# A change to a kernel

A Trainium2 kernel in raw Bass. Each change is traced through the code before it is run; then its result is given, and at the end why.

## The inputs

From the reference program:

~~~python
D_MODEL = 1024
BATCH = 1
SEQ = 1024
DEPTH = 1
DEC_BATCH = 8
DEC_SEQ = 8
PAST_LEN = 1024
PAGE_SIZE = 128
N_META = 16
HEAD_DIM = 64
N_HEADS_A = 8
N_HEADS_B = 8
N_IDX_HEADS = 8
IDX_DIM = 64
TOP_K_MAX = 256
Q_BLOCK = 128
ROPE_THETA = 10000.0
D_FF = 2816
CONV_W = 3
RMS_EPS = 1e-6
WIDTH_A = N_HEADS_A * HEAD_DIM
WIDTH_B = N_HEADS_B * HEAD_DIM
SPLIT_SIZES = (WIDTH_A, WIDTH_A, WIDTH_A, N_IDX_HEADS * IDX_DIM, IDX_DIM, N_IDX_HEADS,
               WIDTH_B, WIDTH_B, WIDTH_B, D_MODEL, D_MODEL)
IN_WIDTH = sum(SPLIT_SIZES)
kernel_name = 'hybrid_dsa_stickbreaking_convffn_step'
_drawn_inputs = setup_inputs
def setup_inputs(seed: int = 0) -> dict:
    key = jax.random.key(seed)
    ks = jax.random.split(key, 24)
    n_pages = PAST_LEN // PAGE_SIZE
    n_phys = (DEC_BATCH * n_pages * 5) // 4
    nrm = lambda k, shape, scale: jax.random.normal(k, shape, jnp.float32) * scale
    page_table = jax.random.permutation(ks[8], n_phys)[:DEC_BATCH * n_pages]
    page_table = page_table.reshape(DEC_BATCH, n_pages).astype(jnp.int32)
    return {
        'x_prompt': nrm(ks[0], (BATCH, SEQ, D_MODEL), 1.0),
        'x_sample': nrm(ks[1], (DEC_BATCH, DEC_SEQ, D_MODEL), 1.0),
        'cache_k_a': nrm(ks[2], (DEPTH, n_phys, PAGE_SIZE, N_HEADS_A, HEAD_DIM), 1.0),
        'cache_v_a': nrm(ks[3], (DEPTH, n_phys, PAGE_SIZE, N_HEADS_A, HEAD_DIM), 1.0),
        'cache_k_idx': nrm(ks[4], (DEPTH, n_phys, PAGE_SIZE, IDX_DIM), 1.0),
        'cache_k_b': nrm(ks[5], (DEPTH, n_phys, PAGE_SIZE, N_HEADS_B, HEAD_DIM), 1.0),
        'cache_v_b': nrm(ks[6], (DEPTH, n_phys, PAGE_SIZE, N_HEADS_B, HEAD_DIM), 1.0),
        'state_conv': nrm(ks[7], (DEPTH, DEC_BATCH, CONV_W - 1, D_FF), 1.0),
        'page_table': page_table,
        'meta_tokens': nrm(ks[9], (N_META, D_MODEL), 1.0),
        'g_attn': 1.0 + nrm(ks[10], (DEPTH, D_MODEL), 0.02),
        'w_in': nrm(ks[11], (DEPTH, D_MODEL, IN_WIDTH), D_MODEL ** -0.5),
        'w_branch_a': nrm(ks[12], (DEPTH, WIDTH_A, D_MODEL), WIDTH_A ** -0.5),
        'w_branch_b': nrm(ks[13], (DEPTH, WIDTH_B, D_MODEL), WIDTH_B ** -0.5),
        'w_o': nrm(ks[14], (DEPTH, D_MODEL, D_MODEL), D_MODEL ** -0.5),
        'g_ffn': 1.0 + nrm(ks[15], (DEPTH, D_MODEL), 0.02),
        'w_up': nrm(ks[16], (DEPTH, D_MODEL, 2 * D_FF), D_MODEL ** -0.5),
        'conv_w': nrm(ks[17], (DEPTH, CONV_W, D_FF), CONV_W ** -0.5),
        'conv_b': nrm(ks[18], (DEPTH, D_FF), 0.02),
        'w_down': nrm(ks[19], (DEPTH, D_FF, D_MODEL), D_FF ** -0.5),
        'g_final': 1.0 + nrm(ks[20], (D_MODEL,), 0.02),
    }
def setup_inputs(seed=0):
    import zlib
    import numpy as np
    out = dict(_drawn_inputs(seed))
    spreads = {}
    factors = {'g_attn': 2.88, 'g_ffn': 2.851, 'conv_b': 5.402, 'g_final': 2.923}
    for name, (base, spread) in spreads.items():
        noise = np.random.default_rng([zlib.crc32(name.encode()), seed]).standard_normal(out[name].shape)
        drawn = base * np.exp(spread * noise) if base else spread * noise
        out[name] = jnp.asarray(drawn.astype(out[name].dtype))
    for name, factor in factors.items():
        out[name] = (out[name] * factor).astype(out[name].dtype)
    return out
~~~

## The kernel

This version passes the check below. Parts that the changes do not touch are left out, as marked.

~~~python
from contextlib import ExitStack, contextmanager
import numpy as np
import concourse.bass as bass
import concourse.mybir as mybir
F32 = mybir.dt.float32
F32R = mybir.dt.float32r
BF16 = mybir.dt.bfloat16
I32 = mybir.dt.int32
ALU = mybir.AluOpType
ACT = mybir.ActivationFunctionType
AX = mybir.AxisListType
P = 128
D = 1024
KC = D // P
META = 16
SEQ = 1024
NP_ROWS = META + SEQ
NB, NQ = 8, 8
# ... lines 19 to 29 left out
NT = (NP_ROWS + P - 1) // P
ROWS = NT * P
TAIL = NP_ROWS - (NT - 1) * P
S_AT = 64
S_ROW = (NT - 1) * P + S_AT
PACKED = NP_ROWS + NB * NQ
# ... lines 36 to 39 left out
O_KB, O_VB, O_GA, O_GB = O_QB + WB, O_QB + 2 * WB, O_QB + 3 * WB, O_QB + 3 * WB + D
IN_W = O_GB + D
# ... lines 42 to 45 left out
    def __init__(self, sem, n=0):
        self.sem, self.n = sem, n
    def up(self, k=1):
        self.n += k
        return self.n
def tile_rows(t):
    return P if t < NT - 1 else TAIL
def key_width(t):
    return min((t + 1) * P, NP_ROWS)
def packed(tiles):
    at, places = 0, {}
    for t in tiles:
        places[t] = at
        at += key_width(t)
# ... lines 60 to 66 stand in the diff
        return nc.alloc_semaphore(f"{tag}_{name}")
    square = sb("square", [P, D])
    gain = sb("gain", [P, D])
    var = sb("var", [P, NT])
    root = sb("root", [P, NT])
    r0 = sb("r0", [P, NT])
    r1 = sb("r1", [P, NT])
# ... lines 74 to 130 stand in the diff
                dve.wait_ge(newton, n + 2)
                dve.tensor_tensor(r1[:, a:b], r0[:, a:b], r0[:, a:b], ALU.mult).then_inc(newton, 1)
                dve.wait_ge(newton, n + 3)
                dve.scalar_tensor_tensor(root[:, a:b], r1[:, a:b], -0.5, var[:, a:b], ALU.mult,
                                         ALU.mult).then_inc(newton, 1)
                dve.wait_ge(newton, n + 4)
                dve.scalar_tensor_tensor(rstd[:, a:b], root[:, a:b], 1.5, r0[:, a:b], ALU.add,
                                         ALU.mult).then_inc(newton, 1)
                dve.wait_ge(newton, n + 5)
            dve.wait_ge(gain_in, 16)
            for t in range(NT + 1):
                for g, (first, _) in enumerate(GROUPS):
                    if t == first:
                        invert_root(g)
                if t < NT:
                    if t >= 2:
                        dve.wait_ge(turns, t - 1)
                    dve.scalar_tensor_tensor(xn[:, t % 2, :], x_all[:, t, :], rstd[:, t:t + 1], gain[:], ALU.mult,
                                             ALU.mult).then_inc(normed, 1)
                if t >= 1:
# ... lines 151 to 162 stand in the diff
                    pe.wait_ge(lo_out, t - 1)
                for c in range(KC):
                    ins = pe.transpose(turned[t % 2][:, c, :], xn[:, t % 2, c * P:(c + 1) * P],
                                       ident[:])
                ins.then_inc(turns, 1)
INDEX_PAIR = [(O_QI, 320, 320), (O_QI + 320, 264, 256)]
HEAD_PAIRS = [[(O_QA, 512, 512), (O_VA, 512, 0)], [(O_KA, 512, 512), (O_QB, 512, 0)]]
PLAIN0, PLAIN_PAIRS = O_KB, 3
def projections(nc, ctx, tag, w_in, cos, sin, hi, lo, w_raw, raw_in, done, proj, head, plain_pairs, behind, selection, load_ahead, load_between=None):
    def sb(name, shape, dt=F32):
        return ctx.enter_context(nc.sbuf_tensor(f"{tag}_{name}", shape, dt))
    def sem(name):
        return nc.alloc_semaphore(f"{tag}_{name}")
# ... lines 176 to 209 left out
    with nc.Block() as block:
# ... lines 211 to 240 left out
        def _(act):
# ... lines 242 to 248 left out
            def body(k, two, following):
                for s in range(2):
                    width, turned = two[s][1:]
                    for t in range(NT):
                        v = NT * s + t
                        if not turned:
# ... lines 255 to 257 left out
                            act.activation(staged[v % RING][:, 0:width], acc[v % RING][:, 0:width],
                                           ACT.Copy).then_inc(evacuated[v % RING], 1)
# ... lines 260 to 319 left out
        def _(pe):
            def body(k, two, following):
                for s in range(2):
                    width = two[s][1]
                    pe.wait_ge(lo_made, 2 * k + s + 1)
                    for t in range(NT):
                        v = NT * s + t
                        if not (is_first(k) and v < RING):
                            pe.wait_ge(evacuated[v % RING], 3 * k + v // RING)
                        at = slice(t * P, (t + 1) * P)
                        out = acc[v % RING][:, 0:width]
                        for c in range(KC):
                            pe.matmul(out, hi[:, c, at], w_hi[s][:, c, 0:width], start=c == 0, stop=False)
                            pe.matmul(out, hi[:, c, at], w_lo[s][:, c, 0:width], start=False, stop=False)
                            ins = pe.matmul(out, lo[:, c, at], w_hi[s][:, c, 0:width], start=False, stop=c == KC - 1)
                        ins.then_inc(products, 1)
            pairs(pe, body)
class Steps:
    def __init__(self, sem, per, unit=1):
        self.sem, self.per, self.unit = sem, per, unit
# ... lines 340 to 348 left out
    for (steps, _, _), value in zip(waits, values):
# ... lines 350 to 367 left out
        at = (2 * u + s) * PAGES + j
# ... lines 369 to 371 left out
class PromptRows:
    def __init__(self, nc, ctx, proj):
        def sb(name, shape):
            return ctx.enter_context(nc.sbuf_tensor(f"pi_{name}", shape, F32))
        self.tiled = proj.rearrange("(t p) n -> p t n", p=P)
        self.q, self.k, self.w = sb("q_rows", [P, NT, P]), sb("k_rows", [P, NT, 2, HD]), sb("w_in_rows", [P, NT, HEADS])
        self.keys_in, self.weights_in, self.rows_in = (nc.alloc_semaphore(f"pi_{n}")
# ... lines 379 to 384 left out
    def load_queries(self, sp, i):
        sp.dma_start(self.q[:], self.tiled[:, :, bass.ds(O_QI + P * i, P)]).then_inc(self.rows_in, 16)
def sample_index(nc, ctx, proj, loads, rows, sel16, later, ident, scores_out):
    def sb(name, shape, dt=F32):
        return ctx.enter_context(nc.sbuf_tensor(f"si_{name}", shape, dt))
    def sem(name):
        return nc.alloc_semaphore(f"si_{name}")
# ... lines 392 to 401 left out
    turned = [ctx.enter_context(nc.psum_tensor(f"si_turned{i}", [P, 512], F32)) for i in range(3)]
    dots = [ctx.enter_context(nc.psum_tensor(f"si_dots{i}", [P, 512], F32)) for i in range(NC)]
    sums = [ctx.enter_context(nc.psum_tensor(f"si_sums{i}", [2 * NQ, 512], F32)) for i in range(2)]
    rows_in, weights_in, padded, stored = sem("rows_in"), sem("weights_in"), sem("padded"), sem("stored")
    weights_set, turns, turned_out, dotted, relued, summed, sums_out = (
        sem(x) for x in ("weights_set", "turns", "turned_out", "dotted", "relued", "summed", "sums_out"))
# ... lines 408 to 412 left out
    with nc.Block() as block:
        @block.sync
        def _(sp):
            for h in range(HEADS):
                for s in range(2):
                    with nc.allow_non_contiguous_dma(reason="32 numbers"):
                        sp.dma_start(w_rows[s * HQ + h * NQ:s * HQ + (h + 1) * NQ, :],
                                     sample_rows[:, O_WI + h:O_WI + h + 1]
                                     .rearrange("(u s q) a -> s q (u a)", s=2, q=NQ)[s]).then_inc(weights_in, 16)
            rows.load(sp)
            for n in range(6 * PAGES, NB * PAGES):
                loads.load(sp, n)
            sp.wait_ge(padded, NU)
            for u in range(NU):
                sp.wait_ge(sums_out, NC * (u + 1))
                sp.dma_start(scores_out[2 * NQ * u:2 * NQ * (u + 1), :], total[u][:]).then_inc(stored, 16)
            sp.wait_ge(stored, 16 * NU)
        @block.gpsimd
        def _(pool):
            for u in range(NU):
                pool.memset(total[u][:, SK:NP_ROWS], LEAST).then_inc(padded, 1)
        @block.tensor
        def _(pe):
            def turn(u):
# ... lines 437 to 442 left out
                if u == 0:
                    pe.wait_ge(rows_in, ROWS_IN)
                pe.transpose(turned[2][:, 0:NQ], new_keys[:, 2 * u:2 * u + 2, :].rearrange("p s d -> p (s d)"),
                             ident[0:NQ, 0:NQ])
                pe.transpose(turned[2][:, P:P + HQ], q_rows[:, 2 * u:2 * u + 2, :].rearrange("p s d -> p (s d)"),
                             ident[0:HQ, 0:HQ]).then_inc(turns, 1)
# ... lines 449 to 477 left out
        def _(act):
            for h in range(HEADS):
                act.dma_start(q_rows[h * NQ:(h + 1) * NQ, :, :], sample_rows[:, O_QI + h * HD:O_QI + (h + 1) * HD]
                              .rearrange("(s q) d -> q s d", q=NQ)).then_inc(rows_in, 16)
            act.dma_start(new_keys[:], sample_rows[:, O_KI:O_KI + HD]
                          .rearrange("(s q) d -> q s d", q=NQ)).then_inc(rows_in, 16)
            def empty(u):
# ... lines 485 to 490 left out
                act.activation(q_t[u % 2][:], turned[2][:, P:P + HQ], ACT.Copy, scale=HD ** -0.5).then_inc(turned_out, 1)
# ... lines 492 to 506 left out
        def _(dve):
            dve.wait_ge(weights_in, WEIGHTS_IN)
            for u in range(NU):
                ins = dve.tensor_scalar(weigh[u][:], sel16[:], w_rows[:, u:u + 1], HEADS ** -0.5, ALU.mult, ALU.mult)
            ins.then_inc(weights_set, 1)
            for u in range(NU):
                for c, (a, n) in enumerate(CH):
                    v = NC * u + c
                    dve.wait_ge(summed, v + 1)
                    if c < NC - 1:
                        dve.tensor_copy(total[u][:, a:a + n], sums[v % 2][:, 0:n]).then_inc(sums_out, 1)
                    else:
                        dve.tensor_copy(total[u][:, a:PAST], sums[v % 2][:, 0:PAST - a])
                        dve.tensor_tensor(total[u][:, PAST:SK], sums[v % 2][:, PAST - a:n], later[:],
                                          ALU.add).then_inc(sums_out, 1)
FULL_T = 2
INDEX_TILES = list(range(FULL_T, NT))
SCORE_AT, SCORES_W = packed(INDEX_TILES)
def prompt_index(nc, ctx, rows, sample_scores, ident, scores):
    def sb(name, shape, dt=F32):
        return ctx.enter_context(nc.sbuf_tensor(f"pi_{name}", shape, dt))
    def sem(name):
        return nc.alloc_semaphore(f"pi_{name}")
# ... lines 530 to 533 left out
    GROUPS = [(0, 4), (4, 4), (8, 1)]
# ... lines 535 to 539 left out
    turned = [ctx.enter_context(nc.psum_tensor(f"pi_turned{i}", [P, 4, P], F32)) for i in range(2)]
    dots = [ctx.enter_context(nc.psum_tensor(f"pi_dots{i}", [P, 512], F32)) for i in range(RING)]
    keys_in, weights_in, rows_in = rows.keys_in, rows.weights_in, rows.rows_in
# ... lines 543 to 545 left out
    turns = Steps(sem("turns"), len(GROUPS))
    q_out = Steps(sem("q_out"), len(GROUPS))
# ... lines 548 to 550 left out
    with nc.Block() as block:
        @block.sync
        def _(sp):
            for i in range(1, PAIRS):
                sp.wait_ge(turns.sem, turns.at(i, -1))
                rows.load_queries(sp, i)
            sp.wait_ge(zeroed, 1)
            sp.dma_start(scores[S_AT:P, SCORE_AT[NT - 1]:SCORES_W], sample_scores).then_inc(samples_in, 16)
            sp.wait_ge(samples_in, 16)
        @block.gpsimd
        def _(pool):
            pool.memset(scores[:], 0.0).then_inc(zeroed, 1)
            pool.wait_ge(added.sem, added.at(PAIRS - 1, NU - 1))
            for t in INDEX_TILES:
                r = tile_rows(t)
                at = scores[0:r, SCORE_AT[t] + t * P:SCORE_AT[t] + t * P + r]
                ins = pool.affine_select(out=at, in_=at, compare_op=ALU.is_ge, fill=LEAST, base=0,
                                         pattern=[[-1, r]], channel_multiplier=1)
            ins.then_inc(selected, 1)
            pool.wait_ge(selected, 1)
        @block.tensor
        def _(pe):
# ... lines 573 to 580 left out
            pe.wait_ge(keys_out, len(GROUPS))
            with pe.Fori(0, PAIRS) as i:
                pe.wait_ge(rows_in, 16 * i + 16)
                for g, (t0, n) in enumerate(GROUPS):
                    pe.wait_ge(q_out.sem, q_out.at(i, last_user(g, 2, len(GROUPS))))
# ... lines 586 to 596 left out
        def _(act):
            for x in (q_out, relued):
                x.credit(act)
            for g, (t0, n) in enumerate(GROUPS):
                act.wait_ge(keys_turned, g + 1)
                act.activation(k_t[:, t0 * P:(t0 + n) * P], dots[g][:, 0:n * P], ACT.Copy).then_inc(keys_out, 1)
            with act.Fori(0, PAIRS) as i:
                act.wait_ge(dotted.sem, dotted.at(i, -1))
                for g, (t0, n) in enumerate(GROUPS):
                    act.wait_ge(turns.sem, turns.at(i, g))
                    act.activation(q_t[:, t0 * P:(t0 + n) * P], turned[g % 2][:, 0:n, :], ACT.Copy,
                                   scale=HD ** -0.5).then_inc(q_out.sem, 1)
                for c, (u, hh, t, a, n) in enumerate(DOTS):
                    act.wait_ge(dotted.sem, dotted.at(i, c))
                    if a == 0:
                        act.wait_ge(added.sem, added.at(i, last_user(u, NR, NU)))
                    r = tile_rows(t)
                    act.activation(relu[u % NR][0:r, a:a + n], dots[c % RING][0:r, 0:n],
                                   ACT.Relu).then_inc(relued.sem, 1)
        @block.vector
        def _(dve):
            added.credit(dve)
            dve.wait_ge(weights_in, 16)
            dve.tensor_scalar(w_rows[:], w_in_rows[:], HEADS ** -0.5, None, ALU.mult).then_inc(scaled, 1)
            dve.wait_ge(scaled, 1)
            dve.wait_ge(zeroed, 1)
            last = [max(c for c, d in enumerate(DOTS) if d[0] == u) for u in range(NU)]
            with dve.Fori(0, PAIRS) as i:
                for u, (t, hh) in enumerate(UNITS):
                    r, w = tile_rows(t), key_width(t)
                    dve.wait_ge(relued.sem, relued.at(i, last[u]))
                    dve.wait_ge(added.sem, added.at(i, u - 1 if hh else u + 1 - NU))
                    total = scores[0:r, SCORE_AT[t]:SCORE_AT[t] + w]
                    dve.scalar_tensor_tensor(total, relu[u % NR][0:r, 0:w], w_rows[0:r, t, bass.ds(2 * i + hh, 1)],
                                             total, ALU.mult, ALU.add).then_inc(added.sem, 1)
class Bisection:
# ... lines 633 to 636 left out
    def __init__(self, nc, ctx, scores):
        n = len(INDEX_TILES)
        self.flags = ctx.enter_context(nc.sbuf_tensor("bi_flags", [P, SCORES_W], BF16))
        def sb(name, dt=F32):
            return ctx.enter_context(nc.sbuf_tensor(f"bi_{name}", [P, n], dt))
# ... lines 642 to 695 left out
class Selection:
# ... lines 697 to 699 left out
    def __init__(self, nc, ctx, search, spare):
# ... lines 701 to 703 left out
        self.low_half, self.high_half, self.carry = (
            ctx.enter_context(nc.sbuf_tensor(f"tk_{n}", [P, len(INDEX_TILES)], I32))
            for n in ("low_half", "high_half", "carry"))
        self.halves, self.ended, self.causal = (nc.alloc_semaphore(f"tk_{n}") for n in ("halves", "ended", "causal"))
    def place_first(self, nc, ctx):
        self.first = ctx.enter_context(nc.sbuf_tensor("tk_first", [P, FULL_T, FULL_T * P], BF16))
# ... lines 710 to 742 left out
        ins = self.search.count_tile(dve, j, ALU.is_le)
# ... lines 744 to 776 left out
def stick(nc, ctx, proj, ident, q_rows, k_rows, qk_in, selection, sample_mask, load_ahead, out_t):
    def sb(name, shape, dt=F32):
        return ctx.enter_context(nc.sbuf_tensor(f"st_{name}", shape, dt))
    def sem(name):
        return nc.alloc_semaphore(f"st_{name}")
# ... lines 782 to 801 left out
    O_GROUPS = [(0, 4), (4, 8), (8, NT)]
# ... lines 803 to 812 left out
    turned = [ctx.enter_context(nc.psum_tensor(f"st_turned{b}", [P, 4, P], F32)) for b in range(NTB)]
# ... lines 814 to 818 left out
        sem(x) for x in ("made", "taken", "scanned", "weighed", "turns", "turns_out", "used", "o_out"))
# ... lines 820 to 822 left out
    with nc.Block() as block:
# ... lines 824 to 847 left out
        def _(pool):
            pool.memset(forbidden[:], 0.0).then_inc(mask_made, 1)
            pool.wait_ge(mask_made, 1)
            pool.affine_select(out=forbidden[:], in_=forbidden[:], compare_op=ALU.is_gt, fill=NEG, base=0,
                               pattern=[[-1, P]], channel_multiplier=1).then_inc(mask_made, 1)
            pool.tensor_copy(spread_one[:], ident[:]).then_inc(mask_made, 1)
            selection.allow_all(pool)
            for g in range(NG):
                r, w = tile_rows(g % NT), key_width(g % NT)
                for hh in range(2):
                    pool.wait_ge(scanned, 2 * g + hh + 1)
                    x = prob[g % R][hh][0:r, 0:w - 1]
                    pool.tensor_tensor(x, x, rest[g % R][hh][0:r, 1:w], ALU.mult).then_inc(weighed, 1)
        @block.tensor
        def _(pe):
# ... lines 863 to 904 left out
            def use(g):
# ... lines 906 to 911 left out
                first, last = O_GROUPS[group_of[t]]
# ... lines 913 to 980 left out
        def _(dve):
            def evacuate(i, k):
                first, last = O_GROUPS[k]
# ... lines 984 to 1001 left out
def sparse(nc, ctx, proj, ident, q_rows, k_rows, rows_in, selection, out_t, loads):
    def sb(name, shape, dt=F32):
        return ctx.enter_context(nc.sbuf_tensor(f"sp_{name}", shape, dt))
    def sem(name):
        return nc.alloc_semaphore(f"sp_{name}")
# ... lines 1007 to 1022 left out
    turned = [ctx.enter_context(nc.psum_tensor(f"sp_turned{b}", [P, 4, P], F32)) for b in range(NTB)]
# ... lines 1024 to 1042 left out
    with nc.Block() as block:
        @block.sync
        def _(sp):
            stored.credit(sp)
            def load_rows(i):
# ... lines 1048 to 1206 left out
class SampleLoads:
# ... lines 1208 to 1214 left out
    def __init__(self, nc, ctx, proj, caches, pages, sample_mask):
        def sb(name, shape, dt=F32):
            return ctx.enter_context(nc.sbuf_tensor(f"sa_{name}", shape, dt, side="right"))
        def sem(name):
            return nc.alloc_semaphore(f"sa_{name}")
# ... lines 1220 to 1228 left out
        self.numbers_in, self.rows_in, self.masks_in = sem("numbers_in"), sem("rows_in"), sem("masks_in")
# ... lines 1230 to 1233 left out
    def load_rows(self, sp, b):
# ... lines 1235 to 1262 left out
def sample_attn(nc, ctx, loads, own2, spread, mine, strict, forbid, ident, out_ts, next_weights, next_place, next_in):
    def sb(name, shape, dt=F32):
        return ctx.enter_context(nc.sbuf_tensor(f"sa_{name}", shape, dt))
    def sem(name):
        return nc.alloc_semaphore(f"sa_{name}")
# ... lines 1268 to 1272 left out
    rows_in, masks_in, keys_in, values_in = loads.rows_in, loads.masks_in, loads.keys_in, loads.values_in
# ... lines 1274 to 1286 left out
    turned = [ctx.enter_context(nc.psum_tensor(f"sa_turned{k}", [P, 512], F32)) for k in range(2)]
# ... lines 1288 to 1308 left out
    with nc.Block() as block:
# ... lines 1310 to 1338 left out
        def _(pool):
            for s in range(2):
                for b in range(2):
                    pool.memset(q_t[b][s][:], 0.0)
                ins = pool.memset(prob_t[s][:], 0.0)
            ins.then_inc(zeroed, 1)
            pool.wait_ge(rows_in, loads.ROWS_IN)
            for b in range(2):
                for i in range(NB // 2):
                    ins = pool.tensor_tensor(q_wide[b][:, i, :, :], q_rows[b][:, i:i + 1, :].to_broadcast([P, 2, HD]),
                                             own2[:, :, None].to_broadcast([P, 2, HD]), ALU.mult)
                ins.then_inc(widened, 1)
            for u in range(NU):
                b = u % 2
                pool.wait_ge(powered, u + 1)
                if u:
                    pool.wait_ge(new_turned, u)
                pool.tensor_tensor(prob_new[:], prob[b][:, None, PAST:SK].to_broadcast([P, NB, NQ]),
                                   mine[:, u // 2, :, None].to_broadcast([P, NB, NQ]), ALU.mult).then_inc(new_spread, 1)
# ... lines 1358 to 1546 left out
        def _(dve):
# ... lines 1548 to 1582 left out
            def subtract(u):
# ... lines 1584 to 1590 left out
            def keep_own(u):
# ... lines 1592 to 1594 left out
                of = z[u % 2][:, 0, 0:P].rearrange("p (a d) -> p a d", a=2)
# ... lines 1596 to 1630 left out
def merge(nc, ctx, proj, out_ts, w_in, hi, lo, x_all, ident, w_o, w_o_in):
    def sb(name, shape, dt=F32):
        return ctx.enter_context(nc.sbuf_tensor(f"me_{name}", shape, dt))
    def sem(name):
        return nc.alloc_semaphore(f"me_{name}")
# ... lines 1636 to 1640 left out
    turned = ctx.enter_context(nc.psum_tensor("me_turned", [P, KC, P], F32))
# ... lines 1642 to 1646 left out
    turns, hi_out, lo_out = sem("turns"), sem("hi_out"), sem("lo_out")
    def o_raw(t):
        return x_all[:, (t - 1) % NT, :].rearrange("p (a n) -> p a n", a=2 * PAIRS)
    with nc.Block() as block:
# ... lines 1651 to 1678 left out
        def _(pool):
            pool.wait_ge(w_lo_made, NT - 1)
            pool.memset(o_raw(NT - 1)[:, :, TAIL:S_AT], 0.0).then_inc(cleared, 1)
        @block.tensor
        def _(pe):
            def turn(t):
                pe.wait_ge(merged, t + 1)
                if t:
                    pe.wait_ge(lo_out, t)
# ... lines 1688 to 1711 left out
        def _(act):
            def split_o(t):
# ... lines 1714 to 1718 left out
                act.activation(o_hi[t % 2][:], o_raw(t), ACT.Copy).then_inc(o_hi_made, 1)
# ... lines 1720 to 1723 left out
            for c in range(2 * PAIRS):
                act.wait_ge(w_in[c], 16)
                act.activation(w_hi[:, c, :], x_all[:, c, :], ACT.Copy).then_inc(w_hi_made, 1)
# ... lines 1727 to 1729 left out
            for t in range(NT):
# ... lines 1731 to 1733 left out
                act.activation(hi[:, :, t * P:(t + 1) * P], turned[:], ACT.Copy).then_inc(hi_out, 1)
# ... lines 1735 to 1737 left out
        def _(dve):
            def split_o(t):
# ... lines 1740 to 1742 left out
                dve.tensor_tensor(o_lo[t % 2][:], o_raw(t), o_hi[t % 2][:].bitcast(F32),
                                  ALU.subtract).then_inc(o_lo_made, 1)
            split_o(0)
            for c in range(2 * PAIRS):
                dve.wait_ge(w_hi_made, c + 1)
                dve.tensor_tensor(w_lo[:, c, :], x_all[:, c, :], w_hi[:, c, :].bitcast(F32),
                                  ALU.subtract).then_inc(w_lo_made, 1)
            split_o(1)
            for t in range(NT):
# ... lines 1752 to 1761 left out
                dve.wait_ge(hi_out, t + 1)
                at = slice(t * P, (t + 1) * P)
                dve.tensor_tensor(lo[:, :, at], turned[:], hi[:, :, at].bitcast(F32), ALU.subtract).then_inc(lo_out, 1)
def output_norm(nc, ctx, load_rows, w_in, gamma, ident, hi, lo, x_all, load_up):
    def sb(name, shape, dt=F32):
        return ctx.enter_context(nc.sbuf_tensor(f"wo_{name}", shape, dt))
    def sem(name):
        return nc.alloc_semaphore(f"wo_{name}")
    RING, LAG = 3, 2
    w_hi, w_lo = sb("w_hi", [P, KC, D], F32R), sb("w_lo", [P, KC, D], F32R)
    square, gain = sb("square", [P, D]), sb("gain", [P, D])
    xn = [sb(f"xn{b}", [P, D]) for b in range(2)]
    sums, var, root, r0, r1, rstd = (sb(n, [P, NT]) for n in ("sums", "var", "root", "r0", "r1", "rstd"))
    acc = [ctx.enter_context(nc.psum_tensor(f"wo_acc{b}", [P, 2, 512], F32)) for b in range(RING)]
    turned = ctx.enter_context(nc.psum_tensor("wo_turned", [P, KC, P], F32))
    x_in = [sem(f"x_in{t}") for t in range(NT)]
    gain_in = sem("gain_in")
    hi_made, lo_made, products, added, squared = (sem("hi_made"), sem("lo_made"), sem("products"), sem("added"),
                                                  sem("squared"))
    newton, rooted, normed, turns, hi_out, lo_out = (sem("newton"), sem("rooted"), sem("normed"), sem("turns"),
                                                     sem("hi_out"), sem("lo_out"))
    def places(t):
        if t == NT - 1:
            return [(slice(t * P, t * P + TAIL), slice(0, TAIL)), (slice(NP_ROWS, PACKED), slice(S_AT, P))]
        return [(slice(t * P, (t + 1) * P), slice(0, P))]
    with nc.Block() as block:
        @block.sync
        def _(sp):
            sp.dma_start(gain[:], gamma.to_broadcast([P, D])).then_inc(gain_in, 16)
            sp.dma_start(x_all[:, NT - 1, :], load_rows[NT - 1]).then_inc(x_in[NT - 1], 16)
            for t in range(KC):
                sp.wait_ge(lo_made, t + 1)
                sp.dma_start(x_all[:, t, :], load_rows[t]).then_inc(x_in[t], 16)
            load_up(sp, 0)
        @block.scalar
        def _(act):
            def take_hi(t):
# ... lines 1799 to 1801 left out
                ins.then_inc(hi_out, 1)
            for c in range(KC):
                act.wait_ge(w_in[c], 16)
                act.activation(w_hi[:, c, :], x_all[:, c, :], ACT.Copy).then_inc(hi_made, 1)
            for t in range(NT):
                act.wait_ge(added, t + 1)
                if t:
                    act.wait_ge(squared, t)
                act.activation(square[:], x_all[:, t, :], ACT.Square, accum_out=sums[:, t:t + 1]).then_inc(squared, 1)
                act.wait_ge(newton, 5 * t + 1)
                act.activation(root[:, t:t + 1], var[:, t:t + 1], ACT.Sqrt).then_inc(rooted, 1)
# ... lines 1813 to 1817 left out
        def _(pe):
            def turn(t):
                pe.wait_ge(normed, t + 1)
                if t:
                    pe.wait_ge(lo_out, t)
# ... lines 1823 to 1844 left out
        def _(dve):
            for c in range(KC):
                dve.wait_ge(hi_made, c + 1)
                dve.tensor_tensor(w_lo[:, c, :], x_all[:, c, :], w_hi[:, c, :].bitcast(F32),
                                  ALU.subtract).then_inc(lo_made, 1)
            def invert_root(t):
                at, n = slice(t, t + 1), 5 * t
                dve.wait_ge(squared, t + 1)
                dve.tensor_scalar(var[:, at], sums[:, at], 1.0 / D, EPS, ALU.mult, ALU.add).then_inc(newton, 1)
                dve.wait_ge(rooted, t + 1)
                dve.reciprocal(r0[:, at], root[:, at]).then_inc(newton, 1)
                dve.wait_ge(newton, n + 2)
                dve.tensor_tensor(r1[:, at], r0[:, at], r0[:, at], ALU.mult).then_inc(newton, 1)
                dve.wait_ge(newton, n + 3)
                dve.scalar_tensor_tensor(root[:, at], r1[:, at], -0.5, var[:, at], ALU.mult, ALU.mult).then_inc(newton, 1)
                dve.wait_ge(newton, n + 4)
                dve.scalar_tensor_tensor(rstd[:, at], root[:, at], 1.5, r0[:, at], ALU.add, ALU.mult).then_inc(newton, 1)
                dve.wait_ge(newton, n + 5)
            def take_lo(t):
                dve.wait_ge(hi_out, t + 1)
                for to, of in places(t):
                    ins = dve.tensor_tensor(lo[:, :, to], turned[:, :, of], hi[:, :, to].bitcast(F32), ALU.subtract)
                ins.then_inc(lo_out, 1)
            dve.wait_ge(gain_in, 16)
# ... lines 1869 to 1882 left out
def ffn(nc, ctx, up_raw, up_in, load_up, w_down, conv_w, conv_b, state, hi, lo, x_all, sums, conv_out):
    def sb(name, shape, dt=F32):
        return ctx.enter_context(nc.sbuf_tensor(f"ff_{name}", shape, dt))
    def sem(name):
        return nc.alloc_semaphore(f"ff_{name}")
# ... lines 1888 to 1913 left out
    squared = sem("squared")
# ... lines 1915 to 1926 left out
    with nc.Block() as block:
        @block.sync
        def _(sp):
            with nc.allow_non_contiguous_dma(reason="the small weights, once"):
                sp.dma_start(w_sb[:], conv_w).then_inc(small_in, 16)
                sp.dma_start(bias_sb[:], conv_b).then_inc(small_in, 16)
                sp.dma_start(state_sb[:], state).then_inc(small_in, 16)
            def load_down(k):
                sp.dma_start(down_raw[:], w_down[bass.ds(k * P, P), :]).then_inc(down_in, 16)
            def body(k, parity, first, last):
                if not last:
                    sp.wait_ge(up_lo_made, k + 1)
                    load_up(sp, k + 1)
                if not first:
                    sp.wait_ge(down_lo_made, k)
                load_down(k)
            steps(sp, body)
            sp.wait_ge(conv_steps, CONV * NF)
            sp.dma_start(conv_out, ends[:]).then_inc(ends_out, 16)
            sp.wait_ge(ends_out, 16)
        @block.gpsimd
        def _(pool):
            pool.memset(a_ext[:, 0:2], 0.0)
            pool.memset(g[:, NP_ROWS:S_ROW], 0.0).then_inc(cleared, 1)
# ... lines 1951 to 1984 left out
        def _(act):
            def split_up(k, parity):
# ... lines 1987 to 1989 left out
                act.activation(up_hi[parity][:], up_raw[:], ACT.Copy).then_inc(up_hi_made, 1)
            def split_down(k):
# ... lines 1992 to 1994 left out
                act.activation(down_hi[:], down_raw[:], ACT.Copy).then_inc(down_hi_made, 1)
            def split_g(k):
# ... lines 1997 to 1999 left out
                act.activation(g_hi[:], g[:], ACT.Copy).then_inc(g_hi_made, 1)
            def body(k, parity, first, last):
                def take(u):
# ... lines 2003 to 2012 left out
                    act.activation(out, up[n][:], ACT.Copy).then_inc(up_out, 1)
# ... lines 2014 to 2029 left out
            for t in range(NT):
                act.wait_ge(down_added.sem, down_added.at(NF - 1, 2 * t + 1))
                if t:
                    act.wait_ge(squared, t)
                act.activation(b_sb[:, 0:D], x_all[:, t, :], ACT.Square, accum_out=sums[:, t:t + 1]).then_inc(squared, 1)
        @block.vector
        def _(dve):
# ... lines 2037 to 2039 left out
            def split_up(k, parity):
                dve.wait_ge(up_hi_made, k + 1)
                dve.tensor_tensor(up_lo[parity][:], up_raw[:], up_hi[parity][:].bitcast(F32),
                                  ALU.subtract).then_inc(up_lo_made, 1)
            def finish(k):
# ... lines 2045 to 2050 left out
                dve.tensor_tensor(g_lo[:], g[:], g_hi[:].bitcast(F32), ALU.subtract).then_inc(g_lo_made, 1)
                dve.wait_ge(down_hi_made, k + 1)
                dve.tensor_tensor(down_lo[:], down_raw[:], down_hi[:].bitcast(F32),
                                  ALU.subtract).then_inc(down_lo_made, 1)
# ... lines 2055 to 2062 left out
            def body(k, parity, first, last):
# ... lines 2064 to 2067 left out
                if not first:
# ... lines 2069 to 2073 left out
                prompt, samples = g[:, 0:NP_ROWS], g[:, S_ROW:ROWS].rearrange("p (s q) -> p s q", q=NQ)
                tap = [w_sb[:, bass.ds(k, 1), j:j + 1].rearrange("p a b -> p (a b)") for j in range(3)]
                bias = bias_sb[:, bass.ds(k, 1)]
                if not first:
                    dve.wait_ge(g_lo_made, k)
                for j in range(3):
                    if j == 0:
                        dve.tensor_scalar(prompt, a_ext[:, 0:NP_ROWS], tap[0], bias, ALU.mult, ALU.add)
                        ins = dve.tensor_scalar(samples, s_ext[:, :, 0:NQ], tap[0], bias, ALU.mult, ALU.add)
                    else:
                        dve.wait_ge(conv_steps, CONV * k + j)
                        dve.scalar_tensor_tensor(prompt, a_ext[:, j:j + NP_ROWS], tap[j], prompt, ALU.mult, ALU.add)
                        ins = dve.scalar_tensor_tensor(samples, s_ext[:, :, j:j + NQ], tap[j], samples,
                                                       ALU.mult, ALU.add)
                    if j == 2:
                        dve.tensor_copy(ends[:, bass.ds(k, 1), 0:2].rearrange("p a b -> p (a b)"),
                                        a_ext[:, NP_ROWS:NP_ROWS + 2])
# ... lines 2091 to 2093 left out
                if not first:
# ... lines 2095 to 2099 left out
def norm_out(nc, ctx, x_all, sums, gain, y):
    def sb(name, shape, dt=F32):
        return ctx.enter_context(nc.sbuf_tensor(f"no_{name}", shape, dt))
    def sem(name):
        return nc.alloc_semaphore(f"no_{name}")
    gain_sb = sb("gain_sb", [P, D])
    var, root, r0, r1, rstd = (sb(n, [P, NT]) for n in ("var", "root", "r0", "r1", "rstd"))
    out = [sb(f"out{t}", [P, D]) for t in range(NT)]
    gain_in, newton, rooted, made, stored = (sem("gain_in"), sem("newton"), sem("rooted"), sem("made"),
                                             sem("stored"))
    with nc.Block() as block:
        @block.sync
        def _(sp):
            sp.dma_start(gain_sb[:], gain.to_broadcast([P, D])).then_inc(gain_in, 16)
            for t in range(NT):
                sp.wait_ge(made, t + 1)
                sp.dma_start(y[t], out[t][:]).then_inc(stored, 16)
            sp.wait_ge(stored, 16 * NT)
        @block.scalar
        def _(act):
            act.wait_ge(newton, 1)
            act.activation(root[:], var[:], ACT.Sqrt).then_inc(rooted, 1)
        @block.vector
        def _(dve):
            dve.tensor_scalar(var[:], sums[:], 1.0 / D, EPS, ALU.mult, ALU.add).then_inc(newton, 1)
            dve.wait_ge(rooted, 1)
            dve.reciprocal(r0[:], root[:]).then_inc(newton, 1)
            dve.wait_ge(newton, 2)
            dve.tensor_tensor(r1[:], r0[:], r0[:], ALU.mult).then_inc(newton, 1)
            dve.wait_ge(newton, 3)
            dve.scalar_tensor_tensor(root[:], r1[:], -0.5, var[:], ALU.mult, ALU.mult).then_inc(newton, 1)
            dve.wait_ge(newton, 4)
            dve.scalar_tensor_tensor(rstd[:], root[:], 1.5, r0[:], ALU.add, ALU.mult).then_inc(newton, 1)
            dve.wait_ge(newton, 5)
            dve.wait_ge(gain_in, 16)
            for t in range(NT):
                dve.scalar_tensor_tensor(out[t][:], x_all[:, t, :], rstd[:, t:t + 1], gain_sb[:], ALU.mult,
                                         ALU.mult).then_inc(made, 1)
def program(nc, a, y, proj, conv_out):
    internal = lambda name, shape, dt=F32: nc.dram_tensor(name, shape, dt, kind="Internal").ap()
    sample_scores = internal("sample_scores", [NB * NQ, NP_ROWS])
    sample_mask = internal("sample_mask", [NB * NQ, SK], BF16)
    out_ts = tuple(internal(f"out_t_{b}", [PAIRS, P, ROWS]) for b in "ab")
    constants = ("ident", "sel16", "later", "own2", "spread", "mine", "strict", "forbid")
    with ExitStack() as whole:
# ... lines 2145 to 2156 stand in the diff
        scores = score_scope.enter_context(nc.sbuf_tensor("scores", [P, SCORES_W], F32, side="right"))
        w_raw = score_scope.enter_context(nc.sbuf_tensor("w_raw", [P, KC, 512], F32, side="right"))
        search = Bisection(nc, mask_scope, scores)
        behind_weights = w_raw[:].rearrange("p c n -> p (c n)")
        stick_rows = [behind_weights[:, ROWS * k:ROWS * (k + 1)].rearrange("p (t n) -> p t n", t=NT) for k in range(2)]
        selection = Selection(nc, mask_scope, search, behind_weights[:, 2 * ROWS:])
        stick_in, sparse_in = nc.alloc_semaphore("stick_in"), nc.alloc_semaphore("sparse_in")
        tiled = proj.rearrange("(t p) n -> p t n", p=P)
        def load_stick(sp):
            sp.dma_start(stick_rows[0], tiled[:, :, O_QB:O_QB + P]).then_inc(stick_in, 16)
            sp.dma_start(stick_rows[1], tiled[:, :, O_KB:O_KB + P]).then_inc(stick_in, 16)
        with nc.cleanup_on_exit():
            with ExitStack() as scope:
                hi, lo = split_rows(scope, "h")
                raw_in = nc.alloc_semaphore("raw_in")
                with ExitStack() as key_scope:
                    index_loads = IndexLoads(nc, key_scope, a["pages"], a["cache_k_idx"])
                    def load_first_block(engine):
                        col, width, _ = INDEX_PAIR[0]
                        engine.dma_start(w_raw[:, :, 0:width], a["w_in"].rearrange("(c p) n -> p c n", p=P)
                                         [:, :, col:col + width]).then_inc(raw_in, 16)
                        index_loads.load_numbers(engine)
                        for n in range(2 * PAGES):
                            index_loads.load(engine, n)
                    def load_pages(engine, v):
                        for n in range(2 * PAGES + 2 * v, min(2 * PAGES + 2 * v + 2, 6 * PAGES)):
# ... lines 2183 to 2190 stand in the diff
                    prompt_rows = PromptRows(nc, key_scope, proj)
                    with ExitStack() as ctx:
                        sample_index(nc, ctx, proj, index_loads, prompt_rows, c["sel16"], c["later"], c["ident"],
                                     sample_scores)
                    with ExitStack() as ctx:
                        prompt_index(nc, ctx, prompt_rows, sample_scores, c["ident"], scores)
                with ExitStack() as ctx:
                    search.semaphores(nc)
                    projections(nc, ctx, "pr", a["w_in"], a["cos"], a["sin"], hi, lo, w_raw, raw_in, 2, proj,
                                HEAD_PAIRS, PLAIN_PAIRS, None, selection, load_stick)
        sparse_rows = [mask_scope.enter_context(nc.sbuf_tensor(f"sp_{n}_rows", [P, NT, P], F32)) for n in "qk"]
# ... lines 2202 to 2205 left out
        with score_scope, ExitStack() as ctx:
            stick(nc, ctx, proj, c["ident"], *stick_rows, stick_in, selection, sample_mask, load_sparse, out_ts[1])
        caches = (a["cache_k_a"], a["cache_v_a"]), (a["cache_k_b"], a["cache_v_b"])
        loads = SampleLoads(nc, load_scope, proj, caches, a["pages"], sample_mask)
        with mask_scope, ExitStack() as ctx:
            sparse(nc, ctx, proj, c["ident"], *sparse_rows, sparse_in, selection, out_ts[0], loads)
        with nc.cleanup_on_exit():
            with ExitStack() as scope:
                x_all = scope.enter_context(nc.sbuf_tensor("x_all", [P, NT, D], F32))
                w_in = [nc.alloc_semaphore(f"branch_w_in{k}") for k in range(2 * PAIRS)]
                w_o_in = [nc.alloc_semaphore(f"w_o_in{k}") for k in range(KC)]
                with load_scope, ExitStack() as ctx:
                    sample_attn(nc, ctx, loads, c["own2"], c["spread"], c["mine"], c["strict"], c["forbid"], c["ident"],
                                out_ts, (a["w_branch_a"], a["w_branch_b"]), x_all, w_in)
                with ExitStack() as wide:
                    hi, lo = split_rows(wide, "m")
                    with ExitStack() as ctx:
                        merge(nc, ctx, proj, out_ts, w_in, hi, lo, x_all, c["ident"], a["w_o"], w_o_in)
# ... lines 2224 to 2230 left out
                    with ExitStack() as ctx:
                        output_norm(nc, ctx, a["x"], w_o_in, a["g_ffn"], c["ident"], hi, lo, x_all, load_up)
                    with ExitStack() as ctx:
                        ffn(nc, ctx, up_raw, up_in, load_up, a["w_down"], a["conv_w"], a["conv_b"], a["state"], hi, lo, x_all,
                            sums, conv_out)
                with ExitStack() as ctx:
                    norm_out(nc, ctx, x_all, sums, a["g_final"], y)
def rotary_tables():
    inv = (10000.0 ** (-np.arange(HD // 2) * 2.0 / HD)).astype(np.float32)
    place = np.zeros(ROWS, np.float32)
    place[:NP_ROWS] = np.arange(NP_ROWS)
# ... lines 2242 to 2247 left out
def kernel(**inputs):
# ... lines 2249 to 2251 left out
    rows = np.concatenate([v["meta_tokens"], v["x_prompt"][0], np.zeros((S_ROW - NP_ROWS, D), np.float32),
                           v["x_sample"].reshape(NB * NQ, D)])
# ... lines 2254 to 2256 left out
    before = np.arange(NQ)[None] < query[:, None]
# ... lines 2258 to 2263 left out
    arrays = {
        "x": rows.reshape(NT, P, D), "w_in": v["w_in"][0], "cos": cos, "sin": sin,
        "ident": np.eye(P), "sel16": (row // HQ * NQ + query)[:, None] == np.arange(2 * NQ)[None],
# ... lines 2267 to 2300 left out
~~~

## The check

Each version is built for the chip and then run in the instruction-level simulator with its race detector on. The run must end, and the outputs must be finite and agree with the reference within bounds. A version can fail by a data race, a semaphore race, a deadlock, NaN or inf, wrong values, a read of memory that it has not written, or a refusal by the build. The simulator fills memory that was never written with NaN and refuses most reads of bytes that still belong to an earlier tile.

## Change 1, to the kernel above

~~~diff
--- before.py
+++ after.py
@@ -60,7 +60,7 @@
     return places, at
 def chunks(width, size=512):
     return [(a, min(size, width - a)) for a in range(0, width, size)]
-def norm_transpose(nc, ctx, tag, load_rows, x_all, sums, gamma, ident, hi, lo, packed, prefetch=None):
+def norm_transpose(nc, ctx, tag, load_rows, x_all, sums, gamma, ident, hi, lo, load_constants, constants_in, prefetch):
     def sb(name, shape, dt=F32):
         return ctx.enter_context(nc.sbuf_tensor(f"{tag}_{name}", shape, dt))
     def sem(name):
@@ -74,57 +74,52 @@
     rstd = sb("rstd", [P, NT])
     xn = sb("xn", [P, 2, D])
     turned = [ctx.enter_context(nc.psum_tensor(f"{tag}_turned{i}", [P, KC, P], F32)) for i in range(2)]
-    rows_in = [sem(f"rows_in{t}") for t in range(NT)] if load_rows is not None else None
+    rows_in = [sem(f"rows_in{t}") for t in range(NT)]
     gain_in, squared, newton, rooted, normed = (sem("gain_in"), sem("squared"), sem("newton"), sem("rooted"),
                                                 sem("normed"))
     turns, hi_out, lo_out = sem("turns"), sem("hi_out"), sem("lo_out")
-    GROUPS = [(0, 5), (5, NT)] if load_rows is not None else [(0, NT)]
-    def places(t):
-        if packed and t == NT - 1:
-            return [(slice(t * P, t * P + TAIL), slice(0, TAIL)), (slice(NP_ROWS, PACKED), slice(S_AT, P))]
-        return [(slice(t * P, (t + 1) * P), slice(0, P))]
+    GROUPS = [(0, 2), (2, 5), (5, NT)]
+    SQUARED_FIRST = 5
     with nc.Block() as block:
         @block.sync
         def _(sp):
-            if load_rows is not None:
-                for t in range(NT):
-                    sp.dma_start(x_all[:, t, :], load_rows[t]).then_inc(rows_in[t], 16)
-                    if t == 3:
-                        sp.dma_start(gain[:], gamma.to_broadcast([P, D])).then_inc(gain_in, 16)
-            if load_rows is None:
-                sp.dma_start(gain[:], gamma.to_broadcast([P, D])).then_inc(gain_in, 16)
-            if prefetch:
-                prefetch(sp)
+            for t in range(NT):
+                sp.dma_start(x_all[:, t, :], load_rows[t]).then_inc(rows_in[t], 16)
+                if t == 1:
+                    sp.dma_start(gain[:], gamma.to_broadcast([P, D])).then_inc(gain_in, 16)
+                    load_constants(sp)
+            prefetch(sp)
+            sp.wait_ge(*constants_in)
         @block.scalar
         def _(act):
-            def take_root(g):
-                a, b = GROUPS[g]
-                act.wait_ge(newton, 5 * g + 1)
-                act.activation(root[:, a:b], var[:, a:b], ACT.Sqrt).then_inc(rooted, 1)
-            for t in range(NT if load_rows is not None else 0):
+            def square_rows(t):
                 act.wait_ge(rows_in[t], 16)
                 if t:
                     act.wait_ge(squared, t)
                 act.activation(square[:], x_all[:, t, :], ACT.Square,
                                accum_out=sums[:, t:t + 1]).then_inc(squared, 1)
+            def take_root(g):
+                a, b = GROUPS[g]
+                act.wait_ge(newton, 5 * g + 1)
+                act.activation(root[:, a:b], var[:, a:b], ACT.Sqrt).then_inc(rooted, 1)
+            for t in range(SQUARED_FIRST):
+                square_rows(t)
                 if t + 1 == GROUPS[0][1]:
                     take_root(0)
-            if load_rows is None:
-                take_root(0)
             for t in range(NT):
-                if t + 1 == GROUPS[0][1] and len(GROUPS) > 1:
-                    take_root(1)
+                for g, (first, _) in enumerate(GROUPS):
+                    if t + 1 == first:
+                        take_root(g)
                 act.wait_ge(turns, t + 1)
-                for to, of in places(t):
-                    ins = act.activation(hi[:, :, to], turned[t % 2][:, :, of], ACT.Copy)
-                ins.then_inc(hi_out, 1)
+                act.activation(hi[:, :, t * P:(t + 1) * P], turned[t % 2][:], ACT.Copy).then_inc(hi_out, 1)
+                if t + SQUARED_FIRST < NT:
+                    square_rows(t + SQUARED_FIRST)
         @block.vector
         def _(dve):
             def invert_root(g):
                 a, b = GROUPS[g]
                 n = 5 * g
-                if load_rows is not None:
-                    dve.wait_ge(squared, b)
+                dve.wait_ge(squared, b)
                 dve.tensor_scalar(var[:, a:b], sums[:, a:b], 1.0 / D, EPS, ALU.mult, ALU.add).then_inc(newton, 1)
                 dve.wait_ge(rooted, g + 1)
                 dve.reciprocal(r0[:, a:b], root[:, a:b]).then_inc(newton, 1)
@@ -151,12 +146,12 @@
                     u = t - 1
                     dve.wait_ge(turns, u + 1)
                     dve.wait_ge(hi_out, u + 1)
-                    for to, of in places(u):
-                        ins = dve.tensor_tensor(lo[:, :, to], turned[u % 2][:, :, of], hi[:, :, to].bitcast(F32),
-                                                ALU.subtract)
-                    ins.then_inc(lo_out, 1)
+                    at = slice(u * P, (u + 1) * P)
+                    dve.tensor_tensor(lo[:, :, at], turned[u % 2][:], hi[:, :, at].bitcast(F32),
+                                      ALU.subtract).then_inc(lo_out, 1)
         @block.tensor
         def _(pe):
+            pe.wait_ge(*constants_in)
             for t in range(NT):
                 pe.wait_ge(normed, t + 1)
                 if t >= 2:
@@ -2145,12 +2140,9 @@
         c = {n: whole.enter_context(nc.sbuf_tensor(f"c_{n}", list(a[n].shape), F32)) for n in constants}
         sums = whole.enter_context(nc.sbuf_tensor("sums", [P, NT], F32))
         constants_in = whole.enter_context(nc.semaphore("constants_in"))
-        with nc.Block() as block:
-            @block.sync
-            def _(sp):
-                for n in constants:
-                    sp.dma_start(c[n][:], a[n]).then_inc(constants_in, 16)
-                sp.wait_ge(constants_in, 16 * len(constants))
+        def load_constants(sp):
+            for n in constants:
+                sp.dma_start(c[n][:], a[n]).then_inc(constants_in, 16)
         def split_rows(ctx, name):
             return tuple(ctx.enter_context(nc.sbuf_tensor(f"{name}_{k}", [P, KC, ROWS], F32R)) for k in ("hi", "lo"))
         load_scope, mask_scope, score_scope = ExitStack(), ExitStack(), ExitStack()
@@ -2183,8 +2175,7 @@
                             index_loads.load(engine, n)
                     with ExitStack() as ctx:
                         x_all = ctx.enter_context(nc.sbuf_tensor("x_in", [P, NT, D], F32))
-                        norm_transpose(nc, ctx, "ni", a["x"], x_all, sums, a["g_attn"], c["ident"], hi, lo, False,
-                                       load_first_block)
+                        norm_transpose(nc, ctx, "ni", a["x"], x_all, sums, a["g_attn"], c["ident"], hi, lo, load_constants, (constants_in, 16 * len(constants)), load_first_block)
                     with ExitStack() as ctx:
                         projections(nc, ctx, "pa", a["w_in"], a["cos"], a["sin"], hi, lo, w_raw, raw_in, 0, proj,
                                     [INDEX_PAIR], 0, HEAD_PAIRS[0][0], None, None, load_pages)
~~~

### Trace

1. The hunks, in order.
- Signature: `packed, prefetch=None` gives way to `load_constants, constants_in, prefetch`.
- Setup: `rows_in` is always built, `GROUPS` goes from two to three groups (0,2), (2,5), (5,9), `SQUARED_FIRST = 5` is new, and `places` is removed.
- SP: gain is issued after row 1 instead of row 3, the constants follow it, and a `constants_in` wait ends the program.
- ACT: squares 5 to 8 move between the `hi` copies. Roots are taken per group. The `hi` copy is one instruction per tile.
- DVE: `squared` is always awaited, and the `lo` subtract is one instruction per tile.
- PE: a `constants_in` wait comes before the transposes.
- Program: the separate constants block is removed and becomes a function. The call passes the new arguments.

2. Names and arguments. The call gives `a["x"], x_all, sums, a["g_attn"], c["ident"], hi, lo, load_constants, (constants_in, 16 * len(constants)), load_first_block`, matching the signature in order. `load_constants` is defined in `program` before the call and closes over `c`, `a` and `constants_in`. The removed parameter `packed` no longer hides the module function, and nothing in the body uses it. The other printed norms, `output_norm` and `norm_out`, do not call this function.

3. The constants. Eight names are listed, so eight DMAs of 16 bring `constants_in` to 128, which is exactly the waited value. Can a partial sum meet the wait? The Trainium skill's DMA page warns that in-flight DMAs sharing a semaphore can fill an intermediate count; here 128 is the total of every increment, so meeting it means that all eight landed. PE waits for it before its first `pe.transpose(..., ident[:])`, the only constant read in this function.

4. The removed block carried one wait, SP's on 128. Who now covers readers such as `sel16` and `later` in `sample_index`, or `own2` in `sample_attn`? They stand in later blocks, and `sp.wait_ge(*constants_in)` holds SP inside this block until every constant has landed. The block's end therefore gives the same handoff as the old block's end. The DVE, ACT and Pool code printed here reads no constant before that.

5. SP for a hang. Rows 0 and 1, gain, eight constants, rows 2 to 8, then `load_first_block`, then the wait. The row and constant DMAs have no wait before them. `load_first_block` issues the weight block and page loads; the bodies of `load_numbers` and `load` are left out, but they get the same arguments on the same engine after the row loads, and no new wait stands in front of them. The final wait depends only on DMAs already issued.

6. Gain and rows. DVE still has `dve.wait_ge(gain_in, 16)` before its loop, and gain is one DMA on that semaphore, so moving the issue earlier is covered. Each row tile has its own semaphore, and `square_rows(t)` waits for `rows_in[t]`. DVE reads `x_all[:, t, :]` only after `squared` reached the end of the group, which orders it behind those loads.

7. ACT and DVE, first trips. ACT squares 0 and 1, so `squared` is 2. DVE's `invert_root(0)` waits for 2 and writes `var[0:2]`, newton 1. ACT's `take_root(0)` waits for 1 and raises `rooted` to 1. DVE continues to newton 5 and waits for it. ACT meanwhile squares 2, 3 and 4. DVE at t=0 issues normed 1; at t=1 normed 2, then waits for turns 1 and hi_out 1. PE transposes tile 0 after normed 1 and the constants. ACT at t=0 waits for turns 1, copies `hi`, then squares 5. DVE writes lo tile 0. No cycle here.

8. Second group. At t=2 DVE enters `invert_root(1)`: squared 5 was reached before the ACT copy loop, and newton becomes 6. ACT at t=1 has `t + 1 == 2`, so `take_root(1)` waits for newton 5*1+1 = 6 before its turns 2 wait. DVE waits for rooted 2. Could ACT be stuck earlier, at square 5? That waits for rows_in[5] and squared 5, which are a DMA and its own earlier increment. Newton goes to 10. DVE then needs turns 1 for normed 3, then turns 2 and hi_out 2 for lo tile 1; ACT's copy 1 follows turns 2, which PE gave after normed 2. It advances.

9. Third group, the likeliest place for a cycle. DVE at t=5 waits for squared 9 before normed 6. Square 8 is issued by ACT at t=3, after `hi` copy 3, which needs turns 4. PE's tile 3 needs normed 4 and lo_out 2. DVE gave normed 4 at t=3 and lo_out 3 in that same trip (u=2). Even lo tile 3, at DVE's t=4, needs only hi_out 4, which precedes square 8. So squared reaches 9. DVE writes newton 11, ACT's `take_root(2)` stands at t=4 with first 5 and waits for 11, and it depends on no turns 5. Rooted becomes 3 and newton ends at 15. No cycle.

10. Last trips. ACT's squares stop where t+5 < 9, so t=0..3 cover 5..8; every column is squared once. DVE at t=8 waits for turns 7 for the `xn` slot; at t=9 only lo tile 8 runs, with hi_out 9. PE at t=8 waits for lo_out 7. All these are supplied.

11. Shared scratch. `square` is rewritten by ACT, and each trip waits for `squared >= t`, including `square_rows(5)` after a copy. ACT writes `sums` column 5 while DVE may be reading columns 2:5: disjoint bytes. `root[:, a:b]` is written by ACT, then by DVE after `rooted`; later groups use other columns. The `var` slices are disjoint too. `newton` rises only on DVE, and `invert_root` ends with a wait for n+5, so newton 6 and 11 each have one meaning.

12. PSUM. Each `turned` is 8*128*4 = 4096 bytes, two banks, so the pair takes four. ACT reads `turned[t % 2]` after turns t+1; DVE reads after hi_out u+1, so their reads of one bank are sequenced. PE refills tile t's buffer after lo_out t-1, the finish of tile t-2. The new full-tile slices equal what `places` gave with `packed` False; for t=8 they end at 1152, which is ROWS. The outputs stay fp32r in SBUF, and nothing is added to PSUM or SBUF.

13. Arithmetic. Each group runs the same root correction on its own slice, over rows whose `sums` are complete, so finer groups do not alter the values.

14. Weighing. No fault follows from the printed lines. The riskiest new access is PE's read of `ident`, whose load now runs inside the same block; `pe.wait_ge(*constants_in)` at 128 closes it. The interleaved squares were the next risk, and squared 9 precedes ACT's wait for newton 11. The forecast is a pass, with slight uncertainty in the unseen loader bodies.

Verdict before the run: it passes the check (chance of passing: 91 in 100).

### Result

The version passed the check. It also gave the right result on a Trainium2 chip.

## Why change 1 passed

A near version deadlocked:

~~~text
DeadlockException: Deadlock detected!
simulate(): machine quiescent with 13 timeline(s) still parked — deadlock:
  Core 0: DVE waits for ACT, ACT waits for DVE.
  The program has branches, so an instruction said to be still to come may never run.
  Core 0: DVE is stuck at I-368 (TensorTensor, kernel.py:150): ni_hi_out (Sem127) is 0 and must be >= 1. ACT I-319 (Activation, kernel.py:114) would add 1, but comes 1 instruction after I-317, where ACT is stuck; 8 more instructions would add to it.
  Core 0: ACT is stuck at I-317 (Activation, kernel.py:105): ni_newton (Sem123) is 5 and must be >= 6. DVE I-370 (TensorScalarPtr, kernel.py:123) would add 1, but comes 1 instruct
~~~

From that version to this one:

~~~diff
--- before.py
+++ after.py
@@ -81,5 +81,4 @@
     GROUPS = [(0, 2), (2, 5), (5, NT)]
     SQUARED_FIRST = 5
-    LAST_OF = {b - 1: g for g, (a, b) in enumerate(GROUPS)}
     with nc.Block() as block:
         @block.sync
@@ -109,6 +108,7 @@
                     take_root(0)
             for t in range(NT):
-                if t + SQUARED_FIRST - 1 in LAST_OF:
-                    take_root(LAST_OF[t + SQUARED_FIRST - 1])
+                for g, (first, _) in enumerate(GROUPS):
+                    if t + 1 == first:
+                        take_root(g)
                 act.wait_ge(turns, t + 1)
                 act.activation(hi[:, :, t * P:(t + 1) * P], turned[t % 2][:], ACT.Copy).then_inc(hi_out, 1)
~~~

The weakest place is where ACT takes the second root relative to its `hi` copies. DVE runs `invert_root(1)` at t=2, after the t=1 trip's lo subtract of tile 0, which waits for `hi_out` 1. `take_root(1)` on ACT waits for newton 5*1+1 = 6, which `invert_root(1)` raises. So ACT must make `hi` copy 0 before that root. `if t + 1 == first: take_root(g)` puts root 1 at t=1, after copy 0, and root 2 at t=4, after copy 3, which DVE needs before `invert_root(2)` at t=5.

The near version had `LAST_OF` = {1: 0, 4: 1, 8: 2}. At t=0, t + SQUARED_FIRST - 1 is 4, so root 1 came before copy 0. Its message says so: ACT stuck with `ni_newton` 5 needing 6, DVE stuck with `ni_hi_out` 0 needing 1, and ACT's copy one instruction after its stuck wait. The deciding rule is in the code: on an in-order engine, a wait may not stand before the increment that its own supplier needs.

The constants are held by `pe.wait_ge(*constants_in)` at 8 × 16 = 128, and by SP's same wait at the block's end.

The trace in hindsight. Steps 8 and 9 decided it: root 1 sits after copy 0, root 2 after copy 3. One slip, in step 9: "needs only hi_out 4". DVE also waits for turns 4 there; since copy 3 itself follows turns 4, the conclusion stands. The other counts hold: newton 6 and 11, squared 9, 128 for the constants, column 1152. Step 5 rested on left-out loader bodies, step 4 on the block's end acting as a handoff; the pass settles both for the simulator, and the chip's right result is shown separately.

To carry over. When a change interleaves a second chain of waits into a pipelined loop on two in-order engines, list each engine's waits and increments per trip and check that no wait precedes the increment its supplier needs first.
